# A change to a kernel

A Trainium2 kernel in Tile. Each change is traced through the code before it is run; then its result is given, and at the end why.

## The inputs

From the reference program:

~~~python
D_MODEL = 1024
BATCH = 1
SEQ = 256
DEPTH = 2
CHUNK = 64
HEAD_DIM = 128
MIX_WIDTH = D_MODEL
RET_WIDTH = MIX_WIDTH // 2
SB_WIDTH = MIX_WIDTH - RET_WIDTH
N_RET_HEADS = RET_WIDTH // HEAD_DIM
N_SB_HEADS = SB_WIDTH // HEAD_DIM
D_FF = ((8 * D_MODEL // 3 + 255) // 256) * 256
SB_BLOCK = 128
ROPE_BASE = 10000.0
EPS = 1e-6
IN_WIDTHS = (RET_WIDTH, RET_WIDTH, RET_WIDTH, RET_WIDTH, SB_WIDTH, SB_WIDTH, SB_WIDTH)
IN_WIDTH = sum(IN_WIDTHS)
IN_SPLITS = tuple(int(c) for c in np.cumsum(IN_WIDTHS)[:-1])
GRID_W = 64
CTX_LEN = 256
N_MOD = 9
D_FF_2 = int(math.ceil(8 * D_MODEL / 3 / 128)) * 128
FFN_RES = 0.5
NEG_INF = -1e30
A_WIDTH = D_MODEL // 4
A_HEADS = 4
A_HEAD_DIM = A_WIDTH // A_HEADS
CHUNK_2 = 128
B_WIDTH = D_MODEL // 2
B_HEADS = 4
B_V_DIM = B_WIDTH // B_HEADS
B_QK_DIM = B_V_DIM // 2
C_WIDTH = D_MODEL // 4
C_HEAD_DIM = 64
C_HEADS = C_WIDTH // C_HEAD_DIM
C_KV_HEADS = 2
C_GROUP = C_HEADS // C_KV_HEADS
WINDOW = 128
BLK = 128
W_UV_A = 2 * A_WIDTH
def setup_inputs(seed=0):
    out = dict(first_inputs(seed))
    for name, value in second_inputs(seed + 1).items():
        if name != "x":
            out[name + "_2"] = value
    return out
def setup_inputs(seed=0):
    import zlib
    import numpy as np
    out = dict(_drawn_inputs(seed))
    spreads = {}
    factors = {'ret_norm_g': 5.776,
     'sb_norm_g': 3.325,
     'norm2_g': 3.087,
     'final_g': 2.813,
     'norm_pre_2': 4.546,
     'norm_post_2': 5.186,
     'gmlp_v_gain_2': 25.357,
     'gmlp_b_s_2': 73.425,
     'diff_subln_2': 200.0,
     'swa_sink_2': 8.0}
    for name, (base, spread) in spreads.items():
        noise = np.random.default_rng([zlib.crc32(name.encode()), seed]).standard_normal(out[name].shape)
        drawn = base * np.exp(spread * noise) if base else spread * noise
        out[name] = __import__('jax').numpy.asarray(drawn.astype(out[name].dtype))
    for name, factor in factors.items():
        out[name] = (out[name] * factor).astype(out[name].dtype)
    return out
~~~

## The kernel

This version passes the check below. Parts that the changes do not touch are left out, as marked.

~~~python
# ... lines 1 to 4 stand in the diff
import concourse.bass as bass
import concourse.tile as tile
from concourse import mybir
from concourse._compat import with_exitstack
F32 = mybir.dt.float32
F32R = mybir.dt.float32r
I32 = mybir.dt.int32
AF = mybir.ActivationFunctionType
# ... lines 13 to 15 left out
P = 128
D = 1024
S = 256
KT = D // P
DEPTH = 2
# ... lines 21 to 27 left out
R_SLOTS = 5
RAW_SLOTS = 4
AHEAD = 2
AHEAD_C = 1
DIST = 2
# ... lines 33 to 38 stand in the diff
L_DMA = 1700.0
C_ID = 0
C_ONE = 128
N_BASE = 256
C_COS1 = 0
# ... lines 44 to 57 left out
def const_tables():
    f = np.float32
    t = {n: np.zeros((P, w), f) for n, w in TABLES}
    base, rope1, sb1, c2, dec = (t[n] for n, _ in TABLES)
# ... lines 62 to 98 left out
class Gran:
    def __init__(self, ap, kind):
        self.ap, self.kind = ap, kind
# ... lines 102 to 104 left out
        self.start = self.free = None
        self.hl = None
COST = {
    "col": (5260, (1500, 1200, 1900)),
    "proj": (5260, (0, 500, 700)),
# ... lines 110 to 119 stand in the diff
    "fin": (0, (320, 0, 400)),
    "put": (110, (0, 200, 2500)),
    "start1": (100, (0, 2600, 2600)),
    "start2": (300, (950, 500, 5000)),
    "r1": (650, (500, 0, 700)),
# ... lines 125 to 147 left out
BANKS = {"row": 0, "row_add": 1, "row_last": 0, "happly": 2, "sc2": 2, "bapply": 2}
SPLIT = 620.0
class Unit:
    def __init__(self, kind, fn, grans, deps, stream):
        self.kind, self.fn, self.grans, self.deps, self.stream = kind, fn, grans, deps, stream
        self.pe, self.stages = COST[kind][0], COST[kind][1:]
# ... lines 154 to 159 stand in the diff
class Stream(list):
    __hash__ = object.__hash__
    def __init__(self, name, prio):
        super().__init__()
        self.name, self.prio = name, prio
    def add(self, kind, fn, grans=(), deps=()):
        u = Unit(kind, fn, tuple(grans), tuple(deps), self)
        for g in u.grans:
            g.left += 1
        self.append(u)
        return u
def run(streams, grans, r_slots, raw_slots, load, split):
# ... lines 172 to 176 left out
    tails = []
    crit = set()
    n_tail = 0
    raw_at, dma = [], 0.0
    ready_at = []
    piece = 0
    def issue(now):
        nonlocal dma
        dma = max(dma, now) + L_DMA
        raw_at.append(dma + 2000.0)
        load(len(raw_at) - 1)
    def deps_at(u):
        at = 0.0
        for d, lat in u.deps:
            if d.done is None:
                return None
            at = max(at, d.done + lat)
        return at
    while True:
        best = None
        jobs = []
        for s in streams:
# ... lines 199 to 201 left out
            at = deps_at(u)
            if at is None:
                continue
            if pos[s]:
                at = max(at, s[pos[s] - 1].start)
# ... lines 207 to 213 stand in the diff
            at = max(at, t)
            if any(g.idx >= len(ready_at) for g in u.grans):
                continue
            for g in u.grans:
# ... lines 218 to 227 stand in the diff
            ahead = sum(1 for g in grans[max(0, i - r_slots):i] if g.start is None)
            cls = 0 if ahead < (AHEAD_C if crit else AHEAD) else 2
            jobs.append((max(at, dve), cls, at, None, None))
        job = min(jobs, key=lambda j: j[:3]) if jobs else None
        if job is None and best is None:
            assert all(pos[s] == len(s) for s in streams), [(s.name, pos[s], len(s)) for s in streams]
            return
        if best is not None and (job is None or best[0] <= job[0]):
            at, _, u = best
            pos[u.stream] += 1
            u.start = at
            t = at + u.pe
            banks -= u.banks
            f = u.fn()
            for g in u.grans:
                g.start = at
                g.left -= 1
# ... lines 245 to 251 stand in the diff
            split(i, p)
            dve = b + SPLIT
            act = max(act, b) + SPLIT - 100.0
            piece += 1
            if p == 1:
                ready_at.append(dve + 200.0)
                if len(raw_at) < len(grans):
                    issue(dve)
            continue
        if u.pe == 0 and u.start is None:
            pos[u.stream] += 1
            u.start = b
            if u.crit == 1:
# ... lines 265 to 271 stand in the diff
            dve = b + v
        if a:
# ... lines 274 to 280 stand in the diff
        if u.crit == 2:
            crit.discard(u.stream)
        if u.first:
            for _ in range(raw_slots):
                issue(0.0)
@with_exitstack
def tile_two_blocks(ctx: ExitStack, tc, io, out):
    nc = tc.nc
    V, A, PE, G = nc.vector, nc.scalar, nc.tensor, nc.gpsimd
    ctx.enter_context(tc.manual_schedule())
    cpool = ctx.enter_context(tc.tile_pool(name="cpool", bufs=1))
    raw_p = ctx.enter_context(tc.tile_pool(name="raw_p", bufs=RAW_SLOTS))
    hl_p = ctx.enter_context(tc.tile_pool(name="hl_p", bufs=R_SLOTS))
    wk = ctx.enter_context(tc.tile_pool(name="wk", bufs=1))
    sm = ctx.enter_context(tc.tile_pool(name="sm", bufs=4))
    ps_mm = ctx.enter_context(tc.tile_pool(name="ps_mm", bufs=8, space=PSUM))
# ... lines 297 to 299 left out
    dr = ctx.enter_context(tc.tile_pool(name="dr", bufs=1, space=bass.MemoryType.DRAM))
    res = [wk.tile([P, 2, D], F32, name=f"res{c}") for c in range(2)]
    X, H = 0, 1
    vecs = cpool.tile([P, 306], F32, name="vecs")
    V_N1, V_N2, V_RET, V_SB, V_SUB = 0, 16, 32, 40, 48
    V_C, V_PRE, V_POST, V_BM = 50, 66, 114, 162
# ... lines 306 to 310 left out
    sinkt = cpool.tile([P, DEPTH, 4], F32, name="sinkt")
    subg = cpool.tile([P, DEPTH], F32, name="subg")
    ytile = [None, None]
    otile = [None, None]
    fo = [None, None]
    ssq = [None, None]
    ctab = [None, None]
    def t2k(shape, name):
        return wk.tile(shape, F32, tag="t2k", name=name, bufs=4)
    def t1k(shape, name):
        return wk.tile(shape, F32, tag="t1k", name=name, bufs=2)
    def at_ps(shape, name):
        return ps_mm.tile(shape, F32, tag="mm", name=name)
    def mm_ps(shape, name):
        return ps_mm.tile(shape, F32, tag="mm", name=name)
    def st_ps(name):
        return ps_mm.tile([P, 512], F32, tag="mm", name=name)
    WIDTH = {"m": P, "k": GC, "row": 512}
    def wsl(g, part, k, c0, n):
        w = WIDTH[g.kind]
        return g.hl[:, part, k * w + c0:k * w + c0 + n]
    def mm3(ps, lh, ll, rh, rl, first, last):
        PE.matmul(ps, lh, rh, start=first, stop=False)
        PE.matmul(ps, lh, rl, start=False, stop=False)
        PE.matmul(ps, ll, rh, start=False, stop=last)
# ... lines 336 to 346 left out
    def rsqrt_small(v):
        n = v.shape[1]
        y = sm.tile([P, 8], F32, tag="rs_y", name="rs_y")[:, :n]
        a = sm.tile([P, 8], F32, tag="rs_a", name="rs_a")[:, :n]
        vh = sm.tile([P, 8], F32, tag="rs_h", name="rs_h")[:, :n]
# ... lines 352 to 354 left out
        for _ in range(3):
# ... lines 356 to 364 left out
    def rstd_from(ps, n, inv):
        v = sm.tile([P, 8], F32, tag="rs_v", name="rs_v")[:, :n]
        V.tensor_scalar(v, ps, inv, EPS, op0=ALU.mult, op1=ALU.add)
        return rsqrt_small(v)
    def bcast(rb, y):
        for j in range(y.shape[1]):
            PE.matmul(rb[:, j * P:(j + 1) * P], y[:, j:j + 1].to_broadcast([P, P]), ident,
                      start=True, stop=True)
    def sq_piece(c, b, e, src):
        if b == 0 and e == 0:
            ssq[c] = sm.tile([P, 2, 2], F32, tag=f"ssq{c}", name="ssq", bufs=2)
        A.activation(t2k([P, 512], "sq"), src, AF.Square, scale=D ** -0.5, accum_out=ssq[c][:, b, e:e + 1])
    def rpiece(c, b, e):
        return res[c][:, b, e * 512:(e + 1) * 512]
    def rstd_tok(c):
        v = sm.tile([P, 8], F32, tag="rs_v", name="rs_v")[:, :2]
        for b in range(2):
            V.tensor_scalar(v[:, b:b + 1], ssq[c][:, b, 0:1], ssq[c][:, b, 1:2], EPS, op0=ALU.add, op1=ALU.add)
        return rsqrt_small(v)
    def pre_units(st, c, gain_of, shift_of, deps):
# ... lines 385 to 395 stand in the diff
            def fn():
                if i == 0:
                    ytile[c] = wk.tile([P, 2, KT, S], F32R, tag=f"y{c}", name=f"y{c}")
                y, z = ytile[c], box["z"]
                ps = mm_ps([P, 2, S], "mm_y")
# ... lines 401 to 404 left out
                def tail():
                    ks = [(2 * i + j, ps[:, j, :]) for j in range(2)]
                    if shift_of is None:
                        for k, q in ks:
                            A.activation(y[:, 0, k, :], q, AF.Copy, scale=gain_of(k))
                        for k, q in ks:
                            V.scalar_tensor_tensor(y[:, 1, k, :], q, gain_of(k), y[:, 0, k, :],
                                                   op0=ALU.mult, op1=ALU.subtract)
                        return
                    t = [t1k([P, S], "t") for _ in range(2)]
                    for k, q in ks:
                        A.activation(y[:, 0, k, :], q, AF.Identity, bias=shift_of(k), scale=gain_of(k))
                    for (k, q), t_ in zip(ks, t):
                        V.scalar_tensor_tensor(t_, q, gain_of(k), y[:, 0, k, :], op0=ALU.mult, op1=ALU.subtract)
                    for (k, q), t_ in zip(ks, t):
                        V.tensor_scalar_add(y[:, 1, k, :], t_, shift_of(k))
# ... lines 421 to 423 left out
        for i in range(4):
            u = st.add("tr", tr(i), deps=d)
            d = ()
        u.crit = 2
        return u
# ... lines 429 to 442 stand in the diff
        return u
    def coef_unit(st, l, c, j):
        def fn():
            ctab[c] = wk.tile([P, D], F32, tag=f"coef{c}", name=f"coef{c}")
            r = (2 * j + c) * 8
            G.dma_start(ctab[c], coefd[l][r:r + 8, :].rearrange("k p -> (k p)").unsqueeze(0).to_broadcast([P, D]))
        st.add("none", fn, deps=[(mod_done[l, j], 0.0)])
    def row_units(st, c, gp, src_of, first, last, mode, deps):
        u = None
        order = ((0, 0), (0, 1), (1, 0), (1, 1)) if last else ((0, 0), (1, 0), (0, 1), (1, 1))
        for n_, (b, e) in enumerate(order):
            def fn(b=b, e=e, n_=n_):
                if first and n_ == 0:
                    if mode == "sb":
                        t = wk.tile([P, 2, D], F32, tag=f"A{c}", name=f"fo{c}")
                        fo[c] = [[t[:, x, y * 512:(y + 1) * 512] for y in range(2)] for x in range(2)]
                    else:
                        fo[c] = [[None, None], [None, None]]
                if mode == "sb":
                    ps = mm_ps([P, 512], "mm_r")
                else:
                    if first:
                        fo[c][b][e] = mm_ps([P, 512], "mm_f")
                    ps = fo[c][b][e]
                op, cl = (True, True) if mode == "sb" else (first, last)
# ... lines 468 to 471 left out
                def tail():
                    if mode == "sb":
                        if first:
                            A.copy(fo[c][b][e], ps)
                        else:
                            V.tensor_add(fo[c][b][e], fo[c][b][e], ps)
                    elif mode == "res" and last:
# ... lines 479 to 486 stand in the diff
            u.banks = int(first or mode == "sb")
            u.keep = int(first and mode != "sb")
            u.frees = int(last and mode == "res")
        return u
    def ffn(st, c, gg, gu, gd, mode, dep, pace):
        abox = {}
        cols = {}
        def col(j):
            def fn():
# ... lines 496 to 498 left out
                def tail():
                    sg = t1k([P, S], "sg")
                    A.activation(sg, ps[:, 0, :], AF.Silu)
                    a = t1k([P, S], "a")
                    V.tensor_mul(a, sg, ps[:, 1, :])
                    if j == 0:
                        abox["t"] = wk.tile([P, 4, 2, S], F32R, tag=f"B{c}", name=f"a{c}")
                    hl = abox["t"][:, j % 4]
                    A.copy(hl[:, 0, :], a)
                    V.tensor_sub(hl[:, 1, :], a, hl[:, 0, :])
                    abox[j] = hl
                return tail
            cols[j] = st.add("col", fn, grans=[gg[j], gu[j]], deps=dep if j == 0 else ())
            pace.append(cols[j])
        def row(s):
# ... lines 514 to 516 left out
            return row_units(st, c, gd[s], src, s == 0, s == NJ // 2 - 1, mode,
# ... lines 518 to 534 left out
    sx = Stream("x", 2)
# ... lines 536 to 542 left out
    def start0():
        rn = t1k([P, P], "rn")
# ... lines 545 to 547 left out
        for b in range(2):
            nc.sync.dma_start(res[X][:, b, :], io["x"][0, b * P:(b + 1) * P, :])
        for n, tag in (("rope1", "kc"), ("sb1", "vc"), ("dec", "B1")):
            T1[n] = wk.tile([P, dict(TABLES)[n]], F32, tag=tag, name="tab_" + n)
# ... lines 552 to 554 left out
        def ld(r, at, src, n):
            G.dma_start(r[at:at + n, :], src)
# ... lines 557 to 569 left out
        G.dma_start(sinkt.rearrange("p l h -> p (l h)"),
# ... lines 571 to 573 left out
        G.dma_start(res[H], io["ctx_2"][0].rearrange("(b p) d -> p b d", p=P))
    def start1():
        for b in range(2):
            for e in range(2):
                sq_piece(X, b, e, rpiece(X, b, e))
        ps = at_ps([P, 512], "at_v")
        PE.transpose(ps[:, :16], tok["rn"][:16, :], ident[:16, :16])
        A.copy(vecs[:, :16], ps[:, :16])
    def start2():
        ps = at_ps([P, 512], "at_v")
        n = [(16, 50), (66, 96), (162, 72), (234, 72)]
        for r, (at, m) in zip(tok["rows"], n):
            PE.transpose(ps[:, at:at + m], r[:m, :], ident[:m, :m])
# ... lines 587 to 589 left out
        pr = t1k([P, DEPTH, 2, 64], "pr")
        V.tensor_mul(pr, lp[:, :, 0:4:2, :], lp[:, :, 1:4:2, :])
        sl = sm.tile([P, DEPTH, 2], F32, tag="sl", name="sl", bufs=1)
        V.tensor_reduce(sl, pr, axis=AX.X, op=ALU.add)
        el = sm.tile([P, DEPTH, 2], F32, tag="el", name="el", bufs=1)
        A.activation(el, sl, AF.Exp)
# ... lines 596 to 600 left out
    u = sx.add("none", start0)
    u.crit, u.first = 1, True
    u_s1 = sx.add("start1", start1)
# ... lines 604 to 606 left out
    def mod_units(l, lo, hi, pace, after, buffers):
# ... lines 608 to 610 left out
        def load(g):
            if g < g1:
                i, k = divmod(g, 8)
                G.dma_start(M["raw"][g % len(M["raw"])], wm[k * P:(k + 1) * P, i * D:(i + 1) * D])
        def part(g, c):
            i, k = divmod(g, 8)
# ... lines 617 to 630 left out
        def total(i, c, e):
            def fn():
# ... lines 633 to 636 left out
                def tail():
                    V.tensor_reduce(m, ps, axis=AX.X, op=ALU.add)
                    at = V_BM + 72 * l + 8 * i + 4 * e
                    V.tensor_add(m, m, vecs[:, at:at + 4])
                return tail
            return fn
        def fin(j):
            cf = sm.tile([P, 2, KT], F32, tag="cf", name="cf", bufs=1)
            pre = vecs[:, V_PRE + (l * 3 + j) * 8:V_PRE + (l * 3 + j) * 8 + 8]
            post = vecs[:, V_POST + (l * 3 + j) * 8:V_POST + (l * 3 + j) * 8 + 8]
            i1, i2 = (3 * j + 1) * 8, (3 * j + 2) * 8
            for c in range(2):
                V.scalar_tensor_tensor(gain[l][c][:, j, :], modt[l][:, c, i1:i1 + 8], 1.0, pre,
                                       op0=ALU.add, op1=ALU.mult)
                V.scalar_tensor_tensor(cf[:, c, :], modt[l][:, c, i2:i2 + 8],
                                       0.5 if j != 1 else 1.0, post, op0=ALU.mult, op1=ALU.mult)
            M["cf"] = cf
        def put(j):
            ps = st_ps("st_c")
            PE.transpose(ps[0:16, :P], M["cf"].rearrange("p c k -> p (c k)"), ident)
            def tail():
                t = t1k([P, S], "cft")
                A.copy(t[0:16, :P], ps[0:16, :P])
                G.dma_start(coefd[l][16 * j:16 * j + 16, :], t[0:16, :P])
# ... lines 661 to 664 left out
        for g in range(g0, g1):
            i, k = divmod(g, 8)
            dep = ([(u_part, MGAP)] if g > g0 else [(pace, 0.0)]) + after
            if k == 0 and i >= lo + 2:
                dep.append((totals[l, i - 2], 0.0))
            u = smod.add("part", part(g, 0), deps=dep)
            u = u_part = smod.add("part", part(g, 1), deps=[(u, MGAP)])
# ... lines 672 to 686 left out
    def block1_layer(l, dep):
        gw = load_mix(io["w_in"][l], IN1 // GC, (4, 5, 12, 13))
        B = {}
        def alloc1():
            kq = wk.tile([P, 2, 4, S], F32, tag="k2", name="kq")
            vg = wk.tile([P, 2, 4 * S], F32, tag="v2", name="vg1")
            skq = wk.tile([P, 2, 4, S], F32, tag="A0", name="skq")
            svo = wk.tile([P, 2, 4 * S], F32, tag="A1", name="svo")
# ... lines 695 to 699 left out
        u = pre_units(sx, X, lambda k: vecs[:, V_N1 + 8 * l + k:V_N1 + 8 * l + k + 1], None, dep)
# ... lines 701 to 706 left out
                def tail():
                    hb = gi % 2
                    dst = B[name][:, 2 * hb:2 * hb + 2, :]
                    t2 = t2k([P, 2, S], "rt")
                    cos = T1["rope1"][:, C_COS1:C_COS1 + S].unsqueeze(1).to_broadcast([P, 2, S])
                    V.tensor_mul(dst, ps, cos)
                    for a, b in ((0, 64), (64, 0)):
                        sn = T1["rope1"][b:b + 64, C_SIN1:C_SIN1 + S].unsqueeze(1).to_broadcast([64, 2, S])
                        V.tensor_mul(t2[a:a + 64], ps[b:b + 64], sn)
                    V.tensor_add(dst, dst, t2)
                return tail
            return fn
        def plain(name, gi, scale):
            def fn():
# ... lines 721 to 724 left out
                def tail():
                    hb = gi % 2
                    dst = B[name][:, 2 * hb:2 * hb + 2, :]
                    if name == "rg":
                        A.activation(dst, ps, AF.Silu)
                    elif scale != 1.0:
                        A.mul(dst, ps, scale)
                    else:
                        A.copy(dst, ps)
# ... lines 734 to 739 left out
                def tail():
                    hb = gi % 2
                    A.copy(B[name][:, :, hb * GC:(hb + 1) * GC], ps)
# ... lines 743 to 750 left out
        for fn, gi, nm in order:
            ev[nm] = sx.add("rope1" if nm[:2] in ("rk", "rq") else "proj", fn, grans=gw[gi], deps=first)
# ... lines 753 to 760 left out
        for h in range(4):
# ... lines 762 to 764 left out
                def tail():
                    w = t2k([P, 384], "rw")
                    V.tensor_mul(w, ps[:, :384], T1["dec"][:, h * 384:(h + 1) * 384])
                    B["rw", h] = w
                return tail
            def r2(h=h):
                if h == 0:
                    B["rq2"] = wk.tile([P, 4, S], F32, tag="wt", name="rq2", bufs=2)
                ps = at_ps([P, 512], "at_o")
                av(ps, B["rv"], h, B["rw", h])
                def tail():
                    A.copy(B["ro"][:, h, :], ps[:, :S])
# ... lines 777 to 780 left out
                def tail():
                    V.tensor_sub(B["ro"][:, h, :], B["ro"][:, h, :], ps[:, :S])
                    A.activation(B["rq2"][:, h, :], B["ro"][:, h, :], AF.Square)
# ... lines 784 to 792 left out
                def tail():
                    B[name] = rstd_from(ps[:, :8], 8, 1.0 / P)
# ... lines 795 to 797 left out
        for h in range(4):
# ... lines 799 to 801 left out
                def tail():
                    if h % 2 == 0:
                        B["zz"] = wk.tile([P, 2, 384], F32, tag="p", name="z", bufs=3)
                    z = B["zz"][:, h % 2, :]
                    e = t2k([P, 384], "e")
                    A.copy(z, ps[:, :384])
                    A.activation(e, ps[:, :384], AF.Abs)
                    A.activation(e, e, AF.Exp, scale=-1.0)
                    A.activation(e, e, AF.Ln, bias=1.0)
                    def tail2():
                        sp = t2k([P, 384], "sp")
                        V.scalar_tensor_tensor(sp, z, 0.0, e, op0=ALU.max, op1=ALU.add)
                        for o in (0, S):
                            V.tensor_mul(sp[:, o:o + P], sp[:, o:o + P], T1["sb1"][:, C_VALID:C_VALID + P])
                            V.tensor_add(z[:, o:o + P], z[:, o:o + P], T1["sb1"][:, C_NEG:C_NEG + P])
                        B["z", h], B["sp", h] = z, sp
                    return tail2
                return tail
            def s2(h=h):
# ... lines 821 to 826 left out
                def tail():
                    V.tensor_sub(z, z, ps[:, :384])
                    A.activation(z, z, AF.Exp)
                return tail
            def s3(h=h):
                if h == 0:
                    B["sq2"] = wk.tile([P, 4, S], F32, tag="wt", name="sq2", bufs=2)
                ps = at_ps([P, 512], "at_o")
                av(ps, B["sv"], h, B["z", h])
                def tail():
                    A.copy(B["so"][:, h, :], ps[:, :S])
                    A.activation(B["sq2"][:, h, :], ps[:, :S], AF.Square)
                return tail
            sbu.append((s1, s2, s3))
        def rapply():
            rbs = [st_ps("st_rb") for _ in range(2)]
            for hb in range(2):
                bcast(rbs[hb], B["rrs"][:, 4 * hb:4 * hb + 4])
            def tail():
                for hb in range(2):
                    rb = rbs[hb]
                    t = t2k([P, 2, S], "rt")
                    for j in range(2):
                        h = 2 * hb + j
                        V.scalar_tensor_tensor(t[:, j, :], B["ro"][:, h, :],
                                               vecs[:, V_RET + 4 * l + h:V_RET + 4 * l + h + 1],
                                               rb[:, j * S:(j + 1) * S], op0=ALU.mult, op1=ALU.mult)
                    V.tensor_mul(t, t, B["rg"][:, 2 * hb:2 * hb + 2, :])
                    split_o(X, 2 * hb, 2, t)
            return tail
        def sapply():
            rbs = [st_ps("st_rb") for _ in range(2)]
            for hb in range(2):
                bcast(rbs[hb], B["srs"][:, 4 * hb:4 * hb + 4])
            def tail():
                otile[X] = wk.tile([P, 2, KT, S], F32R, tag="y1", name="o0")
                for hb in range(2):
                    rb = rbs[hb]
                    t = t2k([P, 2, S], "rt")
                    for j in range(2):
                        h = 2 * hb + j
                        V.scalar_tensor_tensor(t[:, j, :], B["so"][:, h, :],
                                               vecs[:, V_SB + 4 * l + h:V_SB + 4 * l + h + 1],
                                               rb[:, j * S:(j + 1) * S], op0=ALU.mult, op1=ALU.mult)
                    split_o(X, 4 + 2 * hb, 2, t)
            return tail
        un = {}
        def three(name, fns, dep_of, after):
            for step in range(6):
                for part in (2, 1, 0):
                    h = step - part
                    if 0 <= h < 4:
                        d = dep_of(part, h) + ([(un[name, part - 1, h], 0.0)] if part else after)
                        un[name, part, h] = sat.add(name + str(part + 1), fns[h][part], deps=d)
            return un[name, 2, 3]
        def sdep(part, h):
            i = h // 2
            return [[(ev[f"sk{i}"], 0.0), (ev[f"sq{i}"], 0.0)], [], [(ev[f"sv{i}"], 0.0)]][part]
        def rdep(part, h):
            i = h // 2
            return [[(ev[f"rk{i}"], 0.0), (ev[f"rq{i}"], 0.0)], [(ev[f"rv{i}"], 0.0), (usa, 0.0)], []][part]
# ... lines 888 to 894 left out
        for n_, i in enumerate((2, 3, 0, 1)):
# ... lines 896 to 899 left out
            u = row_units(sx, X, go[i], src, n_ == 0, n_ == 3, "res", dep)
        u = pre_units(sx, X, lambda k: vecs[:, V_N2 + 8 * l + k:V_N2 + 8 * l + k + 1], None, [(u, 0.0)])
        if l == DEPTH - 1:
            def fg():
                ctab[X] = wk.tile([P, D], F32, tag="coef0", name="fing")
                G.dma_start(ctab[X], io["final_g"].unsqueeze(0).to_broadcast([P, D]))
            sx.add("none", fg)
        u = ffn(sx, X, load_m(io["w_gate"][l], NJ), load_m(io["w_up"][l], NJ),
                load_rows(io["w_down"][l], 11), "res", [(u, L_TR)], pace0)
# ... lines 909 to 912 left out
    def fin_norm():
        r = rstd_tok(X)
        for b in range(2):
            for e in range(2):
                V.scalar_tensor_tensor(rpiece(X, b, e), rpiece(X, b, e), r[:, b:b + 1],
                                       ctab[X][:, e * 512:(e + 1) * 512], op0=ALU.mult, op1=ALU.mult)
                sq_piece(X, b, e, rpiece(X, b, e))
    u_fin = sx.add("fin_norm", fin_norm, deps=dep)
    def mod_buf1():
        a = wk.tile([P, 2, 2, D], F32, tag="y1", name="modacc")
        r = [wk.tile([P, 2, D], F32, tag=t, name="modraw") for t in ("k2", "v2")]
        return [t[:, x, :] for t in r for x in range(2)], [[a[:, x, 0, :], a[:, x, 1, :]] for x in range(2)]
    def mod_buf2():
        r = wk.tile([P, 2, D], F32, tag="k2", name="modraw")
        r2 = [wk.tile([P, D], F32, tag="p", name="modraw", bufs=3) for _ in range(2)]
        a = wk.tile([P, 2, D], F32, tag="v2", name="modacc")
        a2 = [wk.tile([P, D], F32, tag="wt", name="modacc", bufs=2) for _ in range(2)]
# ... lines 930 to 936 left out
    def open2():
        for b in range(2):
            for e in range(2):
                sq_piece(H, b, e, rpiece(H, b, e))
        C2["t"] = wk.tile([P, N_C2], F32, tag="c2", name="tab_c2")
# ... lines 942 to 945 left out
    def attn2(l, c, main, gw, kv_only, dep, kvdeps):
        B = {}
# ... lines 948 to 964 left out
            def tail():
                cos = C2["t"][:, C_COS2:C_COS2 + S].unsqueeze(1).to_broadcast([P, m, S])
                sin = C2["t"][:, C_SIN2:C_SIN2 + S].unsqueeze(1).to_broadcast([P, m, S])
                t = t2k([P, 2, S], "t2")
                V.tensor_mul(t[:, :m, :], ps[:, :m, :], sin)
                V.tensor_mul(dst, src, cos)
                V.tensor_add(dst, dst, t[:, :m, :])
            return tail
        def step(name, fn, g, deps=(), after=None):
# ... lines 974 to 978 left out
            if after is not None:
                late.append(lambda: ev.__setitem__(name, main.add("kcvc2" if name == "kcvc" else "rope2", after, deps=[(u, 0.0)])))
        def alloc():
            at = wk.tile([P, KT, S], F32, tag=f"A{c}", name=f"at{c}")
            bt = wk.tile([P, KT, S], F32, tag=f"B{c}", name=f"bt{c}")
            B["q"], B["qc"], B["cos"] = at[:, 0:4], at[:, 4:6], at[:, 6:8]
            B["bo"], B["gv"], B["gu"] = bt[:, 0:4], bt[:, 4:6], bt[:, 6:8]
            if c == H:
                K2["k"] = wk.tile([P, 4, 512], F32, tag="k2", name="k2")
                K2["v"] = wk.tile([P, 4, 512], F32, tag="v2", name="v2")
                K2["kc"] = wk.tile([P, 512], F32, tag="kc", name="kc")
                K2["vc"] = wk.tile([P, 4, P], F32, tag="vc", name="vc")
        def roped(name, gi, dst_of, scale, nop, deps=()):
            box = {}
            def fn():
# ... lines 994 to 996 left out
                def tail():
                    t = dst_of() if c == H else t2k([P, 2, S], "kr")
                    if scale == 1.0:
                        A.copy(t, ps)
                    else:
                        A.mul(t, ps, scale)
                    box["t"] = t
                return tail
            def after():
                return rope2(dst_of(), box["t"], 2)
# ... lines 1007 to 1011 left out
                def tail():
                    A.copy(K2["v"][:, n0:n0 + 2, i * GC:(i + 1) * GC], ps)
                return tail
            step(f"vb{i}", fn, gw[7 + i])
        def kcvc():
            box = {}
            def fn():
                ps = colps(9)
                def tail():
                    t = t2k([P, 2, S], "kcr")
                    A.copy(t, ps)
                    box["t"] = t
                return tail
            def after():
                t = box["t"]
# ... lines 1027 to 1030 left out
                def tail():
                    A.copy(K2["vc"][:, n0:n0 + 2, :].rearrange("p b n -> p (b n)"), ps[:, :S])
                    if c == X:
                        rot()
                    else:
                        V.tensor_copy(K2["kc"][:, half], t[:, 0, :])
                return tail
            step("kcvc", fn, gw[9], (), after)
        def uvv():
            def fn():
                ps = mm_ps([P, 2, GC], "mm_c")
                proj_t(ps, gw[1], ytile[c])
                def tail():
                    vf = B["gv"]
                    A.activation(vf, ps, AF.Gelu_apprx_tanh)
                    def tail2():
                        v = vf.rearrange("p b n -> p (b n)").rearrange("p (a d) -> p a d", d=64)
                        q = t2k([P, 8, 64], "t2")
                        V.tensor_mul(q, v, v)
                        ss = sm.tile([P, 8], F32, tag="gss", name="gss", bufs=2)
                        V.tensor_reduce(ss, q, axis=AX.X, op=ALU.add)
                        r = rstd_from(ss, 8, 1.0 / 64)
                        V.tensor_mul(v, v, r.unsqueeze(2).to_broadcast([P, 8, 64]))
                        V.tensor_mul(vf, vf, K2["vg"].unsqueeze(1).to_broadcast([P, 2, GC]))
                    return tail2
# ... lines 1056 to 1070 left out
        if c == H or l == DEPTH - 1:
            def layer_consts():
                ws = t2k([P, 4, P], "wsr")
                nc.sync.dma_start(ws, io["gmlp_w_s_2"][l].rearrange("h p q -> p h q"))
                vb_ = wk.tile([P, 512], F32, tag="vgbs", name="vgbs")
# ... lines 1076 to 1083 left out
            def wst():
# ... lines 1085 to 1087 left out
                K2["ws"] = wk.tile([P, 4, P], F32, tag="ws", name="ws")
                return lambda: A.copy(K2["ws"], ps)
            late.append(lambda: main.add("wst", wst))
        uvv()
        roped("qb0", 2, lambda: B["q"][:, 0:2, :], 0.125, 1)
        uvu()
        roped("qb1", 3, lambda: B["q"][:, 2:4, :], 0.125, 1)
        roped("qc", 4, lambda: B["qc"], 0.125, 1)
        flush()
        def ptile():
            return wk.tile([P, 2, 512], F32, tag="p", name="p", bufs=3)
        def soft(p, ps, extra=None):
            m = sm.tile([P, 1], F32, tag="m", name="m", bufs=8)
            V.tensor_reduce(m, ps[:, :n], axis=AX.X, op=ALU.max, negate=True)
            if extra is not None:
                V.scalar_tensor_tensor(m, extra, -1.0, m, op0=ALU.mult, op1=ALU.min)
            s = sm.tile([P, 1], F32, tag="s", name="s", bufs=8)
            A.activation(p[:, :n], ps[:, :n], AF.Exp, bias=m, accum_out=s)
            if extra is not None:
                e = sm.tile([P, 1], F32, tag="e", name="e", bufs=8)
                A.activation(e, extra, AF.Exp, bias=m)
                return p, (s, e)
            return p, (s, None)
        def recip(se):
            s, e = se
            if e is not None:
                V.tensor_add(s, s, e)
            r = sm.tile([P, 1], F32, tag="r", name="r", bufs=8)
            V.reciprocal(r, s)
            return r
        def transpose_w(w, wt, b):
            ps = at_ps([P, 4, P], "at_t")
            for j in range(nk):
                PE.transpose(ps[:, j, :], w[:, j * P:(j + 1) * P], ident)
            return lambda: A.copy(wt[:, :nk, b * P:(b + 1) * P], ps[:, :nk, :])
        items = []
        for h in range(4):
            for b in range(2):
                def sc(h=h, b=b):
                    pt = ptile()
                    pss = [at_ps([P, 512], "at_s") for _ in range(2)]
                    for m in range(2):
                        PE.matmul(pss[m][:, :n], B["q"][m * 64:m * 64 + 64, h, b * P:(b + 1) * P],
                                  K2["k"][m * 64:m * 64 + 64, h, 0:n], start=True, stop=True)
                    def tail():
                        for m in range(2):
                            B["p", h, b, m] = soft(pt[:, m, :], pss[m])
                    return tail
                def tr(h=h, b=b):
                    (p0, s0), (p1, s1) = B["p", h, b, 0], B["p", h, b, 1]
                    r0, r1 = recip(s0), recip(s1)
                    V.scalar_tensor_tensor(r1, r1, -1.0, lamt[:, l:l + 1], op0=ALU.mult, op1=ALU.mult)
                    V.tensor_scalar_mul(p1[:, :n], p1[:, :n], r1)
                    V.scalar_tensor_tensor(p0[:, :n], p0[:, :n], r0, p1[:, :n], op0=ALU.mult, op1=ALU.add)
                    B["w"] = B.get("w", []) + [p0]
                def trp(h=h, b=b):
                    if b == 0:
                        B["wt", h] = wk.tile([P, 4, S], F32, tag="wt", name="wt", bufs=2)
                    return transpose_w(B["w"].pop(0), B["wt", h], b)
                def avf(h=h):
# ... lines 1148 to 1151 left out
                    def tail():
                        A.copy(B["bo"][:, h, :], ps[:, :S])
                        B["bq"] = t1k([P, S], "bq")
                        A.activation(B["bq"], ps[:, :S], AF.Square)
                    return tail
                def bst(h=h):
                    if h == 0:
                        B["brv"] = sm.tile([P, 8], F32, tag=f"brv{c}", name="brv", bufs=1)
# ... lines 1160 to 1162 left out
                    def tail():
                        V.tensor_scalar(B["brv"][:, 2 * h:2 * h + 2], ps[:, 0:2], 1.0 / P, EPS, op0=ALU.mult, op1=ALU.add)
                        if h == 3:
                            B["brs"] = rsqrt_small(B["brv"])
                    return tail
                d = [(ev[f"kb{h // 2}"], 0.0), (ev[f"qb{h // 2}"], 0.0)]
                items.append(("sc2", sc, d, (tr, trp),
                              (avf, [(ev["vb0"], 0.0), (ev["vb1"], 0.0)], bst) if b == 1 else None))
        for v in range(2):
            for g in range(2):
                for b in range(2):
                    hh = v * 2 + g
                    def sc(v=v, g=g, b=b, hh=hh):
                        ps = at_ps([P, 512], "at_s")
                        PE.matmul(ps[:, :n], B["qc"][v * 64:v * 64 + 64, g, b * P:(b + 1) * P],
                                  K2["kc"][v * 64:v * 64 + 64, 0:n], start=True, stop=True)
                        def tail():
                            if c == X:
                                o = S + (1 - b) * P
                                V.tensor_add(ps[:, o:o + P], ps[:, o:o + P], C2["t"][:, C_BAND + b * P:C_BAND + (b + 1) * P])
                            B["pc", hh, b] = soft(ptile()[:, 0, :], ps, sinkt[:, l, hh:hh + 1])
                        return tail
                    def tr(hh=hh, b=b):
                        p, se = B["pc", hh, b]
                        V.tensor_scalar_mul(p[:, :n], p[:, :n], recip(se))
                        B["w"] = B["w"] + [p]
                    def trp(hh=hh, b=b):
                        if b == 0:
                            B["wtc", hh] = wk.tile([P, 4, S], F32, tag="wt", name="wtc", bufs=2)
                        return transpose_w(B["w"].pop(0), B["wtc", hh], b)
                    def avc(v=v, g=g, hh=hh):
                        ps = at_ps([P, 512], "at_c")
                        sl = slice(g * 64, g * 64 + 64)
                        for j in range(nk):
                            PE.matmul(ps[sl, :S], K2["vc"][:, j, v * 64:v * 64 + 64],
                                      B["wtc", hh][:, j, :], start=(j == 0), stop=(j == nk - 1))
                        def tail():
                            A.copy(B["cos"][sl, v, :], ps[sl, :S])
                            if hh == 3:
                                split_o(c, 6, 2, B["cos"])
                        return tail
                    d = [(ev["kcvc"], 0.0), (ev["qc"], 0.0)]
                    items.append(("sc1", sc, d, (tr, trp), (avc, [], None) if b == 1 else None))
# ... lines 1206 to 1211 left out
            def tail():
                t = t2k([P, 2, 2, P], "t2")
                for i in range(2):
                    V.tensor_add(t[:, i], ps[:, i], K2["bs"][:, i, :].unsqueeze(1).to_broadcast([P, 2, P]))
                tf = t.rearrange("p i b n -> p i (b n)")
                V.tensor_mul(tf, tf, B["gu"])
                split_o(c, 0, 2, tf)
            return tail
        def bapply():
            otile[c] = wk.tile([P, 2, KT, S], F32R, tag=f"y{c}", name=f"o{c}")
            rbs = [st_ps("st_rb") for _ in range(2)]
            for hb in range(2):
                bcast(rbs[hb], B["brs"][:, 4 * hb:4 * hb + 4])
            def tail():
                for hb in range(2):
                    rb = rbs[hb]
                    V.scalar_tensor_tensor(B["bo"][:, 2 * hb:2 * hb + 2, :], B["bo"][:, 2 * hb:2 * hb + 2, :],
                                           subg[:, l:l + 1], rb.rearrange("p (j n) -> p j n", j=2),
                                           op0=ALU.mult, op1=ALU.mult)
                    split_o(c, 2 + 2 * hb, 2, B["bo"][:, 2 * hb:2 * hb + 2, :])
            return tail
        scu = []
        extra = list(kvdeps)
        def add_sc(i):
            scu.append(sat.add(items[i][0], items[i][1], deps=items[i][2] + extra))
# ... lines 1237 to 1239 left out
        post = []
        last = ub = None
        for i in range(len(items)):
# ... lines 1243 to 1246 left out
            todo, post = post, []
# ... lines 1248 to 1252 left out
            if items[i][4]:
                av, ad, bst = items[i][4]
                def go_av(av=av, ad=ad, bst=bst, tu=tu, n_av=i // 2):
                    kind = "avf" if bst is not None else "avc_last" if n_av == 7 else "avc"
                    u = sat.add(kind, av, deps=[(tu, 0.0)] + ad)
                    if bst is not None:
# ... lines 1259 to 1262 left out
                        post.append(go_bst)
                    return u
                post.append(go_av)
        while post:
            todo, post = post, []
# ... lines 1268 to 1272 left out
    for l in range(DEPTH):
# ... lines 1274 to 1279 left out
        go = [load_rows(io["w_out_2"][l], 4) for _ in range(2)]
# ... lines 1281 to 1284 left out
        for c, main in ((H, sh), (X, sx)):
            mode = "sb" if c == H else XMODE
            u = pre_units(main, c, mgain(l, c, 0), mshift(l, c, 0), cur[c] + [(mod_done[l, 0], 0.0)])
            coef_unit(main, l, c, 0)
            u = ffn(main, c, *f0, mode, [(u, L_TR)] + (dep if c == H and l == 0 else []), pace.setdefault((l, c, 0), []))
            if c == H:
                mod_units(l, 4, 9, pace[l, H, 0][MP0], [], mod_buf2)
            u = post_units(main, c, mode, [(u, 0.0)])
# ... lines 1293 to 1301 left out
            for n_, i in enumerate((1, 2, 0, 3)):
# ... lines 1303 to 1305 left out
                u = row_units(main, c, go[c][i], src, n_ == 0, n_ == 3, "ps", [od[i]])
# ... lines 1307 to 1310 left out
            u = ffn(main, c, *f1, "ps" if last else mode, [(u, L_TR)], pace.setdefault((l, c, 1), []))
            u = post_units(main, c, "ps" if last else mode, [(u, 0.0)])
# ... lines 1313 to 1315 left out
    def finish():
        for b in range(2):
            nc.sync.dma_start(out[0, b * P:(b + 1) * P, :], res[X][:, b, :])
    sx.add("none", finish, deps=cur[X])
    raws = {}
    seen = []
    for st in (sx[:sx.index(u_fin)], sh, sx):
        for u in st:
            for g in u.grans:
                for g in [g] + g.then:
                    if g.idx is None:
                        g.idx = len(seen)
                        seen.append(g)
    def load(i):
        g = seen[i]
        r = raw_p.tile([P, GW], F32, tag="raw", name="raw")
        rv = r.rearrange("p (k n) -> p k n", k={"m": 8, "k": 4, "row": 2}[g.kind])
# ... lines 1333 to 1348 left out
    run([sx, sat, sh, smod, stot], seen, R_SLOTS, RAW_SLOTS, load, split)
# ... lines 1350 to 1353 left out
def kernel(**inputs):
    import numpy as _np
    import concourse.bacc as _bacc
    import concourse.tile as _tile
    from concourse import mybir as _mybir
    from concourse.bass_utils import run_bass_kernel_spmd as _run
# ... lines 1360 to 1362 left out
    for name in _INS + list(tabs):
        a = tabs[name] if name in tabs else _np.ascontiguousarray(inputs[name])
        arrays[f"in_{name}_dram"] = a
        io[name] = nc.dram_tensor(f"in_{name}_dram", a.shape, _mybir.dt.from_np(a.dtype), kind="ExternalInput").ap()
    out = nc.dram_tensor("out_0_dram", (1, S, D), F32, kind="ExternalOutput").ap()
# ... lines 1368 to 1371 left out
~~~

## The check

Each version is built for the chip and then run in the instruction-level simulator with its race detector on. The run must end, and the outputs must be finite and agree with the reference within bounds. A version can fail by a data race, a semaphore race, a deadlock, NaN or inf, wrong values, a read of memory that it has not written, or a refusal by the build. The simulator fills memory that was never written with NaN and refuses most reads of bytes that still belong to an earlier tile. Tile gives a tile its slot at its first write; tiles of one tag take their slots in the order in which the code first writes them, while other ready work may be reordered; a deadlock over slots is found when the kernel is built.

## Change 1, to the kernel above

~~~diff
--- before.py
+++ after.py
@@ -1,4 +1,3 @@
-import heapq
 import math
 from contextlib import ExitStack
 import numpy as np
@@ -33,6 +32,9 @@
 XMODE = "ps"
 MGAP = 0.0
 MP0 = 2
+CLS_H = 0.5
+CLS_T = 0.5
+CLS_P = 1
 GM_AT = 11
 MOD_LAT = 1000.0
 L_TR = -3500.0
@@ -110,10 +112,10 @@
     "rope1": (5260, (2500, 0, 4200)),
     "row": (1295, (0, 0, 100)),
     "row_add": (1295, (650, 0, 850)),
-    "row_last": (1295, (1000, 600, 1500)),
-    "head": (0, (3300, 1200, 3700)),
+    "row_last": (1295, (1200, 600, 1500)),
+    "head": (0, (2250, 0, 2350), (850, 1200, 1400)),
     "tr": (450, (1500, 900, 1900)),
-    "post": (0, (5700, 3000, 6800)),
+    "post": (0, (2250, 0, 2350)) + 2 * ((670, 600, 680),) + ((1300, 600, 1310), (1300, 600, 2100)),
     "none": (0, (0, 0, 0)),
     "part": (0, (1200, 0, 1300)),
     "total": (440, (700, 0, 1300)),
@@ -154,6 +156,7 @@
         self.banks = BANKS.get(kind, 1) if self.pe else 0
         self.start = self.done = None
         self.crit = 0
+        self.cls = {"part": 3, "head": CLS_H, "tr": CLS_T, "post": CLS_P}.get(kind, 1)
         self.first = False
         self.keep = 0
         self.frees = 0
@@ -207,7 +210,7 @@
             if u.pe == 0:
                 v, a, _ = u.stages[0]
                 b = max(at, dve if v else 0.0, act if a else 0.0)
-                jobs.append((b, 3 if u.kind == "part" else 1, at, u, None))
+                jobs.append((b, u.cls, at, u, None))
                 continue
             if u.banks > banks:
                 continue
@@ -218,10 +221,10 @@
                 at = max(at, ready_at[g.idx])
             if best is None or (at, s.prio) < best[:2]:
                 best = (at, s.prio, u)
-        if tails:
-            at, _, u, n, f = tails[0]
+        for tail in tails:
+            at, _, u, n, f = tail
             v, a, _ = u.stages[n]
-            jobs.append((max(at, dve if v else 0.0, act if a else 0.0), 1, at, u, f))
+            jobs.append((max(at, dve if v else 0.0, act if a else 0.0), u.cls, at, u, tail))
         i, p = divmod(piece, 2)
         if i < len(grans) and i < len(raw_at) and (i < r_slots or grans[i - r_slots].free is not None):
             at = raw_at[i] if i < r_slots else max(raw_at[i], grans[i - r_slots].free)
@@ -245,7 +248,7 @@
                 if g.left == 0:
                     g.free = t
             n_tail += 1
-            heapq.heappush(tails, (t, n_tail, u, 0, f))
+            tails.append((t, n_tail, u, 0, f))
             continue
         b, cls, at, u, f = job
         if u is None:
@@ -265,7 +268,8 @@
                 crit.add(u.stream)
             n, f = 0, u.fn
         else:
-            _, _, u, n, f = heapq.heappop(tails)
+            tails.remove(f)
+            n, f = f[3:]
         v, a, lat = u.stages[n]
         nxt = f() if callable(f) else None
         if v:
@@ -274,7 +278,7 @@
             act = b + a
         if n + 1 < len(u.stages):
             n_tail += 1
-            heapq.heappush(tails, (b + lat, n_tail, u, n + 1, nxt))
+            tails.append((b + lat, n_tail, u, n + 1, nxt))
             continue
         u.done = b + lat
         banks += u.banks - u.keep + u.frees
@@ -385,11 +389,13 @@
         box = {}
         def head():
             r = rstd_tok(c)
-            z = wk.tile([P, 2, D], F32, tag=f"A{c}", name=f"z{c}")
-            for e in range(2):
-                V.tensor_scalar_mul(z[:, 0, e * 512:(e + 1) * 512], rpiece(c, 0, e), r[:, 0:1])
-                A.mul(z[:, 1, e * 512:(e + 1) * 512], rpiece(c, 1, e), r[:, 1:2])
-            box["z"] = z
+            def tail():
+                z = wk.tile([P, 2, D], F32, tag=f"A{c}", name=f"z{c}")
+                for e in range(2):
+                    V.tensor_scalar_mul(z[:, 0, e * 512:(e + 1) * 512], rpiece(c, 0, e), r[:, 0:1])
+                    A.mul(z[:, 1, e * 512:(e + 1) * 512], rpiece(c, 1, e), r[:, 1:2])
+                box["z"] = z
+            return tail
         u = st.add("head", head, deps=deps)
         u.crit = 1
         def tr(i):
@@ -429,14 +435,18 @@
     def post_units(st, c, mode, deps):
         def fn():
             r = rstd_tok(c)
-            for b in range(2):
-                for e in range(2):
+            def piece(n):
+                def tail():
+                    b, e = divmod(n, 2)
                     f = fo[c][b][e]
-                    if b == 1 and e == 1:
-                        V.tensor_mul(f, f, ctab[c][:, 512:])
+                    if n >= 2:
+                        V.tensor_mul(f, f, ctab[c][:, e * 512:(e + 1) * 512])
                     V.scalar_tensor_tensor(rpiece(c, b, e), f, r[:, b:b + 1], rpiece(c, b, e),
                                            op0=ALU.mult, op1=ALU.add)
                     sq_piece(c, b, e, rpiece(c, b, e))
+                    return piece(n + 1) if n < 3 else None
+                return tail
+            return piece(0)
         u = st.add("post", fn, deps=deps)
         u.frees = 4 if mode == "ps" else 0
         u.crit = 1
@@ -479,8 +489,9 @@
                         V.tensor_add(rpiece(c, b, e), rpiece(c, b, e), ps)
                     if last:
                         sq_piece(c, b, e, rpiece(c, b, e) if mode == "res" else fo[c][b][e])
-                        if mode != "res" and n_ < 3:
-                            V.tensor_mul(fo[c][b][e], fo[c][b][e], ctab[c][:, e * 512:(e + 1) * 512])
+                        if mode != "res" and 1 <= n_ < 3:
+                            f = fo[c][0][n_ - 1]
+                            V.tensor_mul(f, f, ctab[c][:, (n_ - 1) * 512:n_ * 512])
                 return tail
             kind = "row_last" if last else "row_add" if mode == "sb" else "row"
             u = st.add(kind, fn, grans=[gp[e]], deps=deps if n_ == 0 else ())
~~~

### Trace

**1. The diff, hunk by hunk.**
- `import heapq` goes; `CLS_H`, `CLS_T` = 0.5 and `CLS_P` = 1 arrive.
- `COST`: `row_last` 1000 becomes 1200; `head` gets two stages, `post` five.
- `Unit` gets `self.cls`, which the jobs list uses.
- Tails: one heap head becomes every pending tail; pop becomes `tails.remove(f)`.
- `head`: `rstd_tok` runs first, then a tail that allocates z (tag `A{c}`).
- `post`: `rstd_tok`, then four chained pieces on `fo`, `ctab`, `res`, `ssq`.
- `row_last` tail: the gain multiply moves to an earlier piece.
No shape, pool, bufs or tag is altered.

**2. Scheduler names and tuples.** A tail is `(t, n_tail, u, n, f)`. The job carries the tuple itself, and the branch does `tails.remove(f)` then `n, f = f[3:]`, giving (stage, function). Equality stops at `n_tail`, which is unique, so the right element leaves. For pe = 0 units the first job carries `None`; there `u.start is None` holds and the code sets `n, f = 0, u.fn`. The second stage has `u.start` set and takes the else branch. No printed line still uses `heapq`.

**3. Stage counts.** `post` is `(0, s0)` plus two tuples plus two tuples, so `stages = COST[kind][1:]` has 5 entries. Stage 0 runs `fn` and returns `piece(0)`; stages 1 to 4 run n = 0, 1, 2, 3; `piece(n + 1) if n < 3 else None` ends exactly at stage 4. `head` has two stages: `head` returns `tail`, `tail` returns None. No callable is dropped and none is called late.

**4. Is each quarter of `fo` scaled exactly once?** The last order is (0,0), (0,1), (1,0), (1,1).
- n_ = 0: square of (0,0), no multiply.
- n_ = 1: square of (0,1), then `f = fo[c][0][0]` times columns 0:512.
- n_ = 2: square of (1,0), then `fo[c][0][1]` times 512:1024.
- n_ = 3: square of (1,1) only.
- `post` n = 2: (1,0) times e = 0, 0:512; n = 3: (1,1) times 512:1024.
Four multiplies, each with its own column half. Each square precedes the multiply of the same quarter if the tails keep their order.

**5. Can the n_ = 1 tail overtake n_ = 0?** The job key is (max(at, dve, act), cls, at). Both are `row_last`, with the same stage and cls. PE starts are at least 1295 apart, so n_ = 0 has the smaller `at`: its first key is no larger, and a tie goes to the smaller `at`. Order holds. `post` depends on the unit n_ = 3, so all four squares and both multiplies have been emitted first.

**6. Accumulation across kinds.** In mode "sb", `row_add` needs dve only, while `row_last` needs dve and act. An earlier `row_add` for the same quarter has the smaller `at` and a start no later, so it is emitted first. In mode "ps", `row` has no engine time and its tail precedes too. The sums cannot be squared before their last add.

**7. PSUM banks in mode "ps".** The n_ = 1 tail has V writing fo(0,0) in place while A reads fo(0,1): two tiles, two banks. The matmuls for (0,0) closed at n_ = 0. The PSUM page of the Trainium skill forbids two engines on one bank and quadrant together; where one tile is squared by A and later scaled by V, Tile orders the pair. In `tensor_mul(f, f, ctab...)` there is one PSUM input and fp32 output, which is legal. `banks` gets the four back only when the fifth stage is emitted, after the last read of `fo`.

**8. Does something replace `ctab[c]`, `fo[c]` or `ssq[c]` between pieces?** `coef_unit` reassigns `ctab[c]`, but in the printed stream it follows `pre_units`, whose head waits for `post` to be done; stream positions keep that order. A new `fo[c]` comes with later rows, behind the same head. `ssq[c]` is replaced by piece 0's `sq_piece(c, 0, 0)`, after `rstd_tok` read the old one; piece 3 fills the fourth entry before the next head. The attention units' call lines are left out.

**9. `box["z"]`.** It is now set in stage 2. `tr` reads it when it starts; its first unit takes `deps=d`, whose definition is left out. `d = ()` follows the first use, which fits a dependency on the head unit; `deps_at` returns None until `d.done` is set, and that happens after stage 2. If so, z exists first. z's tag `A{c}` is also used by "sb" `fo`, `at{c}` and block 1's `skq`/`svo`. The post has emitted its `fo` reads before the head begins.

**10. Does holding r across pieces exhaust `sm`?** Tag `rs_y` has bufs = 4, and `rsqrt_small` may return that tile (line left out). During a `post`, r stays live over four pieces. Other holders: the other stream's post or head (1), one `brs` awaiting `bapply`, a transient in `uvv`. That makes about four at the extreme, and X in `post` excludes X's own attention, so three is the ordinary ceiling. `rs_v`, `rs_a` and `rs_h` do not outlive the helper in the printed lines.

**11. Slots under reordered tails.** `t2k` has 4 slots. "sq" is written and never read, so it is released at once. `rw` lives from r1's tail to r2's start, and r2(h) precedes r1(h+1) in `three`. `e` lives from s1's tail to tail2. For X, "kr" lives from an ACT tail to rope2's DVE tail. ACT-only tails may now pass DVE-bound ones: can four "kr" pile up? Col-type projections take 5260 each on PE, so this needs more than 10 µs of DVE backlog while rope2's tail stays unchosen; ties favour the older `at` except for splits, `head`, `tr` and `part`. Unlikely, but the emission times are not computable from what is printed.

**12. `t1k`, 2 slots.** "bq" is held from `avf` to `bst`, while a col tail needs "sg" and "a" together. This contention does not come from a new tile; the reordering only shifts when it occurs. If "a" waits for bq's slot, bst on PE must still be reachable without that V instruction. Its PE predecessors may include `trp`, which needs V's `tr`, so a cycle is conceivable. The printed lines neither form nor exclude it.

**13. Ordering through shared Python state.** `B["w"]` is appended by `tr` and popped by `trp`, both at unit start in stream order. `avc` before `avc_last` (whose tail splits `cos`): the older `at` wins if the left-out costs give `avc` no engine beyond those of `avc_last`; the split is the extra work. `abox` entries come from `col` tails of one kind, so they stay in order. Units that consume tail results in the printed code wait on `done`.

**14. Weighing.** The arithmetic is preserved: four squares, four multiplies and four residual updates, in order. The riskiest new access is V scaling `fo[c][0][n_ - 1]` in the next quarter's tail; it closes by the equal-stage key `(max(at, dve, act), u.cls, at)` and by `1 <= n_ < 3`. The residual risk is a slot cycle over `t1k`/`t2k` under the new emission order, possible but not shown. The forecast is a pass, with deadlock as the runner-up.

Verdict before the run: it passes the check (chance of passing: 77 in 100).

### Result

The version deadlocked.

~~~text
DeadlockException: Deadlock detected!
Tile raw_13927 (needed by I-13928, InstDMACopy from kernel.py::1348) is waiting for a slot of tag 'raw' (without tag= or offset=, a tile's tag is its name) of pool 'raw_p' (bufs=4); all of that tag's slots are held by raw_13242, raw_13276, raw_13414, raw_13461.
Tile coef0_14312 (needed by I-14313, InstDMACopy from kernel.py::458) is waiting for a slot of tag 'coef0' (without tag= or offset=, a tile's tag is its name) of pool 'wk' (bufs=1); all of that tag's slots are held by coef0_11535.
Tile t_13665 (needed by I-13669, InstTensorScalarPtr from kernel.py::424) is waiting for a slot of tag 't1k' of pool 'wk' (bufs=2); all of that tag's slots are held by bq_13662, t_13664.
If the tiles on a line above must be live at the same time, raise bufs= for their tag or give some of them another tag.
  line 1379, in kernel: with _tile.TileContext(nc) as tc:
~~~

## Trying a fix

Step 12 found the cycle over `t1k`. Here the waiter is the modulated `tr` tail: `bq_13662` and `t_13664` fill both slots, and I-13669 needs `t_13665` before `t_13664` is read. Likely `CLS_T` advanced this tail before `bst`. Each tail must hold one slot; `col`'s `sg`/`a` pair likewise.

~~~diff
--- before.py
+++ after.py
@@ -418,10 +418,9 @@
                                                    op0=ALU.mult, op1=ALU.subtract)
                         return
-                    t = [t1k([P, S], "t") for _ in range(2)]
                     for k, q in ks:
                         A.activation(y[:, 0, k, :], q, AF.Identity, bias=shift_of(k), scale=gain_of(k))
-                    for (k, q), t_ in zip(ks, t):
+                    for k, q in ks:
+                        t_ = t1k([P, S], "t")
                         V.scalar_tensor_tensor(t_, q, gain_of(k), y[:, 0, k, :], op0=ALU.mult, op1=ALU.subtract)
-                    for (k, q), t_ in zip(ks, t):
                         V.tensor_scalar_add(y[:, 1, k, :], t_, shift_of(k))
                 return tail
@@ -511,11 +510,10 @@
                     sg = t1k([P, S], "sg")
                     A.activation(sg, ps[:, 0, :], AF.Silu)
-                    a = t1k([P, S], "a")
-                    V.tensor_mul(a, sg, ps[:, 1, :])
+                    V.tensor_mul(sg, sg, ps[:, 1, :])
                     if j == 0:
                         abox["t"] = wk.tile([P, 4, 2, S], F32R, tag=f"B{c}", name=f"a{c}")
                     hl = abox["t"][:, j % 4]
-                    A.copy(hl[:, 0, :], a)
-                    V.tensor_sub(hl[:, 1, :], a, hl[:, 0, :])
+                    A.copy(hl[:, 0, :], sg)
+                    V.tensor_sub(hl[:, 1, :], sg, hl[:, 0, :])
                     abox[j] = hl
                 return tail
~~~

With one `bq` live, a `tr` or `col` tail now adds only one `t1k` tile and finishes with it before it asks for another, so the two slots suffice without more SBUF. The arithmetic is the same. The in-place product adds no unordered access. The main risk is another cycle that this one hid, most likely over `t2k`, where `kr`, `rw` and `sp` live across units; left-out users of `t1k` are a smaller one. Chance of passing: 74 in 100.

The patched version passed the check.

The run confirms that two `t1k` slots suffice once `tr` and `col` tails each hold one tile; the patch cures the fault for the check, and was not run on a chip. It keeps the new order and gives up only the gap between writing and reading each `t` and, in `col`, the separate tile for the product. The `col` hunk was not tested alone. "Step 12 found the cycle" overstates: it paired bq with `sg` and `a` and called a cycle "conceivable". "Each tail must hold one slot" is too strong, since a third slot would also meet the count. `CLS_T` as trigger, and one live `bq`, rest partly on left-out lines.

## Why change 1 failed

The rule is the language's: tiles of one tag share its `bufs` slots, so the tiles that must be live together may not outnumber them. Here the pair in `tr` and one `bq` make three against `bufs=2`. The count alone does not close the cycle: the last use of `bq` must also wait, directly or through other engines, behind the V instruction that wants the slot. The message shows the slots held; the chain back to `bst` runs through lines left out. The `raw` and `coef0` lines of the message name further waiters, and the patch, which touches only `t1k` tiles, cleared those as well.

Those counts also stand in the kernel before the change. Its protection was emission order: one heap of tails served oldest first, every tail at class 1.

On a chip. The build stops while the instructions are being ordered, so no program exists and nothing reaches a chip.

The trace in hindsight. Step 12 came close and stopped. It named `t1k`, 2 slots and "bq" held from `avf` to `bst`, but paired it only with the col tail's "sg" and "a", and closed with "The printed lines neither form nor exclude it." It did not count the tail of `tr`, which is printed.

Step 11 noted that ties do not favour the older `at` for `tr`, yet carried this only to `t2k` and "kr". Step 14 then called the slot cycle "possible but not shown" and let the sound arithmetic of steps 3 and 4 carry the forecast. In the patched version, with `CLS_T` still 0.5, the `t2k` cycle that step 11 weighed did not appear.

To carry over. When a change reorders emission by priority in a manually scheduled kernel, list every user of each small shared tag, count the tiles one unit needs live together, add any tile held across units, and compare the sum with `bufs`. If the sum exceeds it, the kernel rests on the order of emission: check that the last use of each held tile does not wait behind the instruction that wants its slot.
